# A change to a kernel

A Trainium2 kernel in raw Bass. Each change is traced through the code before it is run; then its result is given, and at the end why.

## The inputs

From the reference program:

~~~python
D_MODEL = 1024
BATCH = 1
SEQ = 512
DEPTH = 1
HEAD_DIM = 64
ROPE_THETA = 10000.0
EPS = 1e-6
GRID_W = 64
DIL_PAIRS = ((128, 1), (512, 4), (2048, 16))
N_GROUPS_A = len(DIL_PAIRS)
HEADS_PER_GROUP_A = 4
A_QBLOCK = 64
N_Q_HEADS_B = 8
N_KV_HEADS_B = 2
B_QBLOCK = 128
N_BRANCHES = 2
A_QKV_WIDTH = N_GROUPS_A * 3 * HEADS_PER_GROUP_A * HEAD_DIM
A_OUT_WIDTH = HEADS_PER_GROUP_A * HEAD_DIM
B_Q_WIDTH = N_Q_HEADS_B * HEAD_DIM
B_KV_WIDTH = 2 * N_KV_HEADS_B * HEAD_DIM
IN_WIDTH = A_QKV_WIDTH + B_Q_WIDTH + B_KV_WIDTH + N_BRANCHES * D_MODEL
N_EXPERTS = 64
N_EXPERT_GROUPS = 8
TOPK_GROUPS = 4
TOP_K = 8
EXPERT_FF = D_MODEL // 4
ROUTED_SCALE = 2.5
MOE_BLOCK = 128
kernel_name = 'hybrid_dilated_gqa2d_gated_moe_encoder'
_drawn_inputs = setup_inputs
def setup_inputs(seed: int = 0) -> dict:
    key = jax.random.key(seed)
    ks = jax.random.split(key, 20)
    def nrm(k, shape, scale):
        return jax.random.normal(k, shape, jnp.float32) * scale
    return {
        'x': nrm(ks[0], (BATCH, SEQ, D_MODEL), 1.0),
        'norm1_g': 1.0 + nrm(ks[1], (DEPTH, D_MODEL), 0.02),
        'w_in': nrm(ks[2], (DEPTH, D_MODEL, IN_WIDTH), D_MODEL ** -0.5),
        'q_norm_a': 1.0 + nrm(ks[3], (DEPTH, HEAD_DIM), 0.02),
        'k_norm_a': 1.0 + nrm(ks[4], (DEPTH, HEAD_DIM), 0.02),
        'q_norm_b': 1.0 + nrm(ks[5], (DEPTH, HEAD_DIM), 0.02),
        'k_norm_b': 1.0 + nrm(ks[6], (DEPTH, HEAD_DIM), 0.02),
        'w_branch_a': nrm(ks[7], (DEPTH, A_OUT_WIDTH, D_MODEL), A_OUT_WIDTH ** -0.5),
        'w_branch_b': nrm(ks[8], (DEPTH, B_Q_WIDTH, D_MODEL), B_Q_WIDTH ** -0.5),
        'w_out': nrm(ks[9], (DEPTH, D_MODEL, D_MODEL), D_MODEL ** -0.5),
        'norm2_g': 1.0 + nrm(ks[10], (DEPTH, D_MODEL), 0.02),
        'w_router': nrm(ks[11], (DEPTH, D_MODEL, N_EXPERTS), D_MODEL ** -0.5),
        'router_bias': nrm(ks[12], (DEPTH, N_EXPERTS), 0.01),
        'we_gate': nrm(ks[13], (DEPTH, N_EXPERTS, D_MODEL, EXPERT_FF), D_MODEL ** -0.5),
        'we_up': nrm(ks[14], (DEPTH, N_EXPERTS, D_MODEL, EXPERT_FF), D_MODEL ** -0.5),
        'we_down': nrm(ks[15], (DEPTH, N_EXPERTS, EXPERT_FF, D_MODEL), EXPERT_FF ** -0.5),
        'ws_gate': nrm(ks[16], (DEPTH, D_MODEL, EXPERT_FF), D_MODEL ** -0.5),
        'ws_up': nrm(ks[17], (DEPTH, D_MODEL, EXPERT_FF), D_MODEL ** -0.5),
        'ws_down': nrm(ks[18], (DEPTH, EXPERT_FF, D_MODEL), EXPERT_FF ** -0.5),
    }
def setup_inputs(seed=0):
    import zlib
    import numpy as np
    out = dict(_drawn_inputs(seed))
    spreads = {}
    factors = {'norm1_g': 2.899, 'k_norm_a': 3.505, 'q_norm_b': 8.0, 'k_norm_b': 3.285}
    for name, (base, spread) in spreads.items():
        noise = np.random.default_rng([zlib.crc32(name.encode()), seed]).standard_normal(out[name].shape)
        drawn = base * np.exp(spread * noise) if base else spread * noise
        out[name] = __import__('jax').numpy.asarray(drawn.astype(out[name].dtype))
    for name, factor in factors.items():
        out[name] = (out[name] * factor).astype(out[name].dtype)
    return out
~~~

## The kernel

This version passes the check below. Parts that the changes do not touch are left out, as marked.

~~~python
from contextlib import ExitStack
import numpy as np
import concourse.bass as bass
from concourse import mybir
F32 = mybir.dt.float32
F32R = mybir.dt.float32r
BF16 = mybir.dt.bfloat16
I32 = mybir.dt.int32
ALU = mybir.AluOpType
ACT = mybir.ActivationFunctionType
AXIS = mybir.AxisListType
P = 128
S, D = 512, 1024
T = S // P
K = D // P
HD = 64
HALF = 512
# ... lines 18 to 24 left out
E, FF = 64, D // 4
# ... lines 26 to 29 left out
CAP = 96
# ... lines 31 to 33 left out
SLOT = 3 * K * FF
QKV_CHUNKS = 6
L_GATE = QKV_CHUNKS
L_OUT = L_GATE + 4
# ... lines 38 to 43 left out
NPAIR = 18
# ... lines 45 to 48 left out
CHUNKS = [
    dict(norm=[(QA, 0, 4, 0, 1), (KA, 256, 4, 4, 1)], value=[], pairs=[0, 1, 2, 3]),
    dict(norm=[(QA, 256, 4, 0, 1)], value=[(0, 256, ("A", 0))], pairs=[4, 5]),
    dict(norm=[(KA, 0, 4, 0, 1)], value=[(256, 256, ("A", 1))], pairs=[6, 7]),
    dict(norm=[(QA, 0, 4, 0, 1), (KA, 256, 4, 4, 1)], value=[], pairs=[8, 9, 10, 11]),
    dict(norm=[(QB, 256, 4, 0, 1)], value=[(0, 256, ("A", 2))], pairs=[12, 13]),
    dict(norm=[(QB, 0, 4, 0, 1), (KB, 256, 2, 4, 2)], value=[(384, 128, ("B", 0))],
         pairs=[14, 15, 16, 17]),
]
def host_constants():
    tok = np.arange(S)
# ... lines 60 to 79 left out
    misc = np.concatenate([ident, below, slots, parts.reshape(P, T * 3), S + q], -1)
    return (np.ascontiguousarray(rope, np.float32), np.ascontiguousarray(masks, np.float32),
            np.ascontiguousarray(misc, np.float32))
class Expert:
    def __init__(self, c, i=None):
        self.c, self.i, self.buf = c, i, c % 3
        self.n = c if i is None else 3 * i + c
        self.third = c // 3 if i is None else i + c // 3
    def next(self, d):
        return Expert(self.c + d, self.i)
def wait_for(eng, sem, n):
    if not isinstance(n, int) or n > 0:
        eng.wait_ge(sem, n)
class Steps:
    def __init__(self, eng, sem):
        self.eng, self.sem, self.n, self.at = eng, sem, 0, 0
# ... lines 96 to 99 left out
    def wait(self):
        self.eng.wait_ge(self.sem, self.at + self.n)
def build(nc, a, out, xn2_rows, sum_rows):
    ctx = ExitStack()
    with ctx:
        def sb(name, words, dt=F32):
# ... lines 106 to 120 stand in the diff
        prob_t = sb("prob", 2 * (768 + 2 * HALF))
# ... lines 122 to 127 stand in the diff
        ps_t = ctx.enter_context(nc.psum_tensor("banks", [P, 8 * HALF], F32))
        def view(t, off, *shape):
            n = int(np.prod(shape))
            v = t[:, off:off + n]
            if len(shape) == 1:
                return v
            names = "abcd"[:len(shape)]
            return v.rearrange(f"p ({' '.join(names)}) -> p {' '.join(names)}",
                               **{c: s for c, s in zip(names[1:], shape[1:])})
        def bank(b, n=HALF, off=0):
            return ps_t[:, b * HALF + off:b * HALF + off + n]
        xs = view(xs_t, 0, T, D)
        x_high, x_low = view(x_high_t, 0, K, S), view(x_low_t, 0, K, S)
        w_high, w_low = view(w_high_t, 0, K, HALF), view(w_low_t, 0, K, HALF)
        chunk = view(ring, 0, K, HALF)
        wb_branch = view(ring, K * HALF, 4, HALF)
        wa_branch = view(tab_t, 0, 2, D)
        pairs = view(pairs_t, 0, NPAIR, S)
        merged = view(pairs_t, 0, T, D)
        x_full = view(pairs_t, T * D, K, S)
        x2T = view(pairs_t, T * D, K, S)
# ... lines 149 to 154 left out
        rope_raw = [view(pairs_t, i * T * HD, T, HD) for i in range(4)]
        prob = [view(prob_t, o, w) for o, w in ((0, 768), (768, HALF), (1280, HALF))]
        probT = [view(prob_t, o, w, P) for o, w in ((1792, 6), (2560, 4), (3072, 4))]
        xnorm = [view(prob_t, i * D, D) for i in range(2)]
        yT = view(work_t, 0, 6, S)
        squares = [view(work_t, i * HALF, 8, HD) for i in range(2)]
        normed = [view(work_t, (2 + i) * HALF, 8, HD) for i in range(2)]
        turned = [view(work_t, (4 + i) * HALF, 8, HD) for i in range(2)]
        rotated = [view(work_t, (6 + i) * HALF, 8, HD) for i in range(2)]
# ... lines 164 to 179 left out
        row_t = sb("gain_row", 4 * HD + E)
        eps_c = small_t[:, 100:101]
        first_root = small_t[:, 101:102]
        gated = [view(v_t, i * HALF, HALF) for i in range(2)]
        gatedB = [view(v_t, (2 + i) * HALF, HALF) for i in range(2)]
        xg = [view(v_t, i * D, D) for i in range(3)]
        xgT = [view(xT_t, i * D, K, P)[:, :, 0:CAP] for i in range(3)]
        h_s = view(xT_t, 3 * D, FF)
# ... lines 188 to 193 stand in the diff
            return ps_t[:, b * HALF:(b + 2) * HALF]
        logitsT = view(v_t, 0, S)
        scores = view(prob_t, 0, T, E)
        sel = view(prob_t, 256, T, E)
# ... lines 198 to 203 left out
        low = view(prob_t, 2304, T, E)
# ... lines 205 to 240 left out
        chunk_loaded = sem("chunk_loaded")
        wa_loaded = sem("branch_a_weights_loaded")
        wb_loaded = sem("branch_b_weights_loaded")
        w_high_ready = sem("w_high_ready")
        w_low_dve = sem("w_low_ready_dve")
        w_low_pool = sem("w_low_ready_pool")
# ... lines 247 to 268 left out
        normed_ready = sem("normed_ready")
# ... lines 270 to 272 left out
        pairs_ready = sem("pairs_ready")
# ... lines 274 to 306 left out
        index_ready = sem("index_ready")
        gu_done = sem("gate_up_done")
        silu_ready = sem("silu_ready")
        hid_ready = sem("hidden_ready")
# ... lines 311 to 316 stand in the diff
        gathered = [sem(f"gathered{i}") for i in range(3)]
        g_turned = sem("gathered_turned")
        gT_ready = sem("gatheredT_ready")
        scattered = [sem(f"scattered{i}") for i in range(3)]
# ... lines 321 to 340 left out
        wr_s = sb("w_router_s", K * E)
        wr = wr_s[:, :].rearrange("p (k e) -> p k e", k=K)
        xn2_t = xn2_rows.rearrange("(p t) d -> p t d", t=T)
        sum_t = sum_rows[0:S].rearrange("(p t) d -> p t d", t=T)
        def slot(load):
            return ring[:, (load % NSLOT) * SLOT:(load % NSLOT + 1) * SLOT]
        def high_of(eng, dst, src):
            return eng.copy(dst, src)
        def low_of(eng, dst, src, high):
            return eng.tensor_tensor(dst, src, high.bitcast(F32), ALU.subtract)
        def low_piece(n, k):
            if n == 0:
                return w_low_dve, k + 1
            if k % 2 == 0:
                return w_low_dve, K + K // 2 * (n - 1) + k // 2 + 1
            return w_low_pool, K // 2 * (n - 1) + k // 2 + 1
        def wait_split(eng, n):
            for k in (K - 2, K - 1):
                eng.wait_ge(*low_piece(n, k))
        def wait_chunk_used(eng, n, k):
            if k < K - 1:
                eng.wait_ge(piece_used, (K - 1) * n + k + 1)
            elif n < L_GATE:
                eng.wait_ge(proj_done, T * (n + 1))
            elif n < L_OUT:
                eng.wait_ge(gate_done, T * (n + 1 - L_GATE))
            else:
                eng.wait_ge(out_done, T * (n + 1 - L_OUT))
        def split_low(eng, waiter, n, pieces, done):
# ... lines 370 to 375 stand in the diff
        def expert_slot(ex):
            return (L_EXPERT + ex.c) % NSLOT
        def wait_expert(eng, ex):
            s = expert_slot(ex)
            eng.wait_ge(ring_loaded[s], per_slot[s] + 48 * (ex.third + 1))
        EXPERTS_IN_0 = sum((L_EXPERT + e) % NSLOT == 0 for e in range(E))
        def ffn_parts(s):
            w = ring[:, s * SLOT:(s + 1) * SLOT]
            return (w[:, 0:2 * K * FF].rearrange("p (s k f) -> p s k f", s=2, k=K),
                    w[:, 2 * K * FF:].rearrange("p (c d) -> p c d", c=2))
        NP = QKV_CHUNKS * T
# ... lines 387 to 395 left out
        block = ctx.enter_context(nc.Block())
        def further_blocks(eng, body):
            eng.wait_ge(more_counted, 1)
            count = eng.value_load(ov_list[0:1, 0:1], min_val=0, max_val=NOV)
            with eng.If(count > 0):
                eng.wait_ge(more_listed, 1)
                with eng.Fori(0, count) as j:
                    body(j, eng.value_load(ov_list[0:1, bass.ds(j + 1, 1)], min_val=0, max_val=E - 1))
        @block.sync
        def _(sp):
            for t in range(T):
# ... lines 407 to 410 left out
                if t == 2:
                    for dst, src in [
# ... lines 413 to 415 left out
                    ]:
                        sp.dma_start(dst, src).then_inc(row_loaded, 16)
            for n in range(L_SHARED):
                if n >= 1:
                    wait_split(sp, n - 1)
                if n == L_GATE + 1:
                    sp.wait_ge(pairs_turned, NP)
                    sp.dma_start(wa_branch, wba).then_inc(wa_loaded, 16)
                if n in (L_GATE + 1, L_GATE + 3):
                    half = (n - L_GATE) // 2
                    if half == 1:
                        sp.wait_ge(gate_done, 2 * T)
                    sp.dma_start(wb_branch, wbb[:, :, half * HALF:(half + 1) * HALF]).then_inc(wb_loaded, 16)
                if n < L_GATE:
                    src, c0 = w_in, n * HALF
                elif n < L_OUT:
                    half, br = divmod(n - L_GATE, 2)
                    src, c0 = w_in, GATE_COL0 + br * D + half * HALF
                else:
                    src, c0 = w_out, (n - L_OUT) * HALF
                sp.dma_start(chunk, src[:, :, c0:c0 + HALF]).then_inc(chunk_loaded, 16)
                if n == 0:
                    sp.dma_start(pairs_t[:, 0:4 * T * HD], a["rope"]).then_inc(rope_loaded, 16)
                if n == 1:
                    for dst, src in [
                        (mask_t[:, :], a["masks"]), (wr, w_router),
                        (g2c, a["norm2_g"].rearrange("o (p k) -> (o p) k", k=K)),
                    ]:
                        sp.dma_start(dst, src).then_inc(second_loaded, 16)
            def load(n, dst, src):
                sp.dma_start(dst, src).then_inc(ring_loaded[n % NSLOT], 16)
# ... lines 447 to 463 left out
            def pick(w, n):
                if isinstance(n, int):
# ... lines 466 to 477 left out
            sp.dma_start(sum_rows[S:S + CAP, :], xg[2][0:CAP]).then_inc(spare_stored, 16)
            store_stream(1)
            store_stream(2)
            load_expert(Expert(2), down_done, T)
            store_stream(3)
            load_expert(Expert(3), down_done, T + 1)
            with sp.Fori(0, LOOPS) as i:
                for j in range(3):
                    ex = Expert(LOOP0 + j, i)
                    load_expert(ex, down_done, ex.n + (T - 2))
            for c in range(LAST0, E):
                load_expert(Expert(c), down_done, c + T - 2)
            def further(j, e):
                sp.wait_ge(down_done, j + (E + T))
                w = ring[:, 0:SLOT]
                for i, name in enumerate(("we_gate", "we_up")):
                    sp.dma_start(w[:, i * K * FF:(i + 1) * K * FF],
                                 pick(a[name][0], e).rearrange("(p k) f -> p (k f)", k=K)
                                 ).then_inc(ring_loaded[0], 16)
                sp.dma_start(w[:, 2 * K * FF:], pick(a["we_down"][0], e).rearrange("(p c) d -> p (c d)", c=2)
# ... lines 498 to 503 left out
            sp.dma_start(out[0], sum_rows[0:S]).then_inc(out_stored, 16)
            sp.wait_ge(out_stored, 16)
        @block.scalar
        def _(act_e):
            act_e.wait_ge(ones_ready, 1)
            nc.scalar.activation(first_root, eps_c, ACT.Sqrt)
            for t in range(T + 1):
                if t < T:
                    act_e.wait_ge(x_loaded[t], 16)
                    nc.scalar.activation(junk1, xs[:, t, :], ACT.Square, accum_out=ssq[:, t:t + 1]).then_inc(act, 1)
                    act_e.wait_ge(act, t + 1)
                    nc.scalar.activation(std[:, t:t + 1], ssq[:, t:t + 1], ACT.Sqrt, bias=eps_c,
                                         scale=1.0 / D).then_inc(std1_ready, 1)
                if t >= 1:
                    act_e.wait_ge(xT_ready, t)
                    own = slice((t - 1) * P, t * P)
                    high_of(nc.scalar, x_high[:, :, own], x_full[:, :, own]).then_inc(x_high_ready, 1)
# ... lines 521 to 529 stand in the diff
                pr = CHUNKS[c]["pairs"]
                act_e.wait_ge(pairs_turned, m + 1)
                if m == 0:
                    act_e.wait_ge(tables_ready, 1)
                nc.scalar.copy(pairs[:, pr[0]:pr[0] + len(pr), t * P:(t + 1) * P],
                               bank(4 + m % 2, len(pr) * P).rearrange("p (j q) -> p j q", q=P)
                               ).then_inc(pairs_ready, 1)
            for m in range(NP):
                c, t = divmod(m, T)
                act_e.wait_ge(proj_done, m + 1)
                wait_for(act_e, sums_ready, m - 1)
                nc.scalar.activation(squares[m % 2], bank(m % 4).rearrange("p (h d) -> p h d", d=HD),
                                     ACT.Square).then_inc(squares_ready, 1)
                for c0, n, (br, g) in CHUNKS[c]["value"]:
                    dst = vA[:, t, g, :] if br == "A" else vB[:, t, :]
                    nc.scalar.copy(dst, bank(m % 4, n, c0))
                act_e.wait_ge(sums_ready, m + 1)
                wait_for(act_e, normed_ready, m - 1)
                nc.scalar.activation(hstd[m % 2], hss[m % 2], ACT.Sqrt, bias=eps_c,
# ... lines 549 to 558 stand in the diff
                    wait_for(act_e, probs_turned, n - 2)
                    nc.scalar.activation(prob[i], prob[i] if a_unit else bank(1 + i), ACT.Exp, bias=neg_max[i],
                                         accum_out=den[i]).then_inc(probs_ready, 1)
                if n >= 1:
                    m = n - 1
                    act_e.wait_ge(probs_turned, m + 1)
                    wait_for(act_e, pv_done, m - 2)
# ... lines 566 to 568 left out
            for m in range(NM):
                act_e.wait_ge(gate_done, m + 1)
                wait_for(act_e, product_ready, m - 1)
                nc.scalar.activation(gated[m % 2], bank(4 + 2 * (m % 2)), ACT.Sigmoid).then_inc(gated_ready, 1)
                if m % T == T - 2:
                    split_high(L_GATE + m // T + 1)
            for t in range(T):
                act_e.wait_ge(merged_turned, t + 1)
                for h in range(2):
                    ins = high_of(nc.scalar, x_high[:, 4 * h:4 * h + 4, t * P:(t + 1) * P],
# ... lines 579 to 581 left out
            for t in range(T):
                act_e.wait_ge(h_ready, T + t + 1)
                nc.scalar.activation(junk2, xs[:, t, :], ACT.Square, accum_out=ssq2[:, t:t + 1]).then_inc(act, 1)
                act_e.wait_ge(act, T + t + 1)
                nc.scalar.activation(std2[:, t:t + 1], ssq2[:, t:t + 1], ACT.Sqrt, bias=eps_c,
                                     scale=1.0 / D).then_inc(std2_ready, 1)
            def silu(u, m=CAP):
                act_e.wait_ge(gu_done, u + 1)
                wait_for(act_e, hid_ready, u)
                nc.scalar.activation(act_s[0:m], bank(2, FF)[0:m], ACT.Silu).then_inc(silu_ready, 1)
            def scale_rows(ex):
                act_e.wait_ge(down_done, ex.n + (T + 1))
                act_e.wait_ge(w_ready, ex.n + 1)
                wait_for(act_e, scattered[ex.buf], 16 * ex.third)
# ... lines 596 to 598 left out
            act_e.wait_ge(router_done, T)
            nc.scalar.copy(logitsT[0:E], bank(7)[0:E]).then_inc(logitsT_ready, 1)
            act_e.wait_ge(logits_done, 1)
            for i in range(2):
                act_e.wait_ge(xn2_stored[i], 16 * (T // 2))
            nc.scalar.activation(scores, bank(6, T * E).rearrange("p (t e) -> p t e", e=E),
# ... lines 605 to 622 stand in the diff
                act_e.wait_ge(down_done, j + (E + T + 1))
                nc.scalar.activation(y_s[0][0:CAP], bank2(4)[0:CAP], ACT.Copy,
                                     scale=w_b[0:CAP, 0:1]).then_inc(y_scaled, 1)
            further_blocks(act_e, further)
        @block.vector
        def _(v):
            step = Steps(v, dve)
            nc.vector.memset(ones_t[:, :], 1.0)
            nc.vector.memset(eps_c, EPS).then_inc(ones_ready, 1)
# ... lines 632 to 640 left out
            def store_turned(t, src0, gain, dst):
                for h in range(2):
                    ins = nc.vector.tensor_tensor(
                        dst[:, 4 * h:4 * h + 4, t * P:(t + 1) * P],
# ... lines 645 to 650 left out
            for t in range(T + 2):
# ... lines 652 to 661 left out
                if t >= 2:
                    v.wait_ge(x_high_ready, t - 1)
                    own = slice((t - 2) * P, (t - 1) * P)
                    low_of(nc.vector, x_low[:, :, own], x_full[:, :, own], x_high[:, :, own]).then_inc(x_low_ready, 1)
            split_low(nc.vector, v, 0, range(K), w_low_dve)
            for m in range(NP):
# ... lines 668 to 675 left out
                nc.vector.tensor_tensor(normed[b], bank(m % 4).rearrange("p (h d) -> p h d", d=HD),
                                        spread(hrstd[b], 8, HD), ALU.mult).then_inc(normed_ready, 1)
                v.wait_ge(normed_ready, m + 1)
# ... lines 679 to 681 left out
                for kind, c0, n, o0, copies in CHUNKS[c]["norm"]:
                    blocks = 1 if kind in (QA, KA) else 2
                    hw = HD // (2 * blocks)
                    src = normed[b][:, c0 // HD:c0 // HD + n, :].rearrange("p h (b s x) -> p h b s x", b=blocks, s=2)
                    tab = sing[kind][:, t, :].rearrange("p (b s x) -> p b s x", b=blocks, s=2)
                    for cp in range(copies):
                        dst = turned[b][:, o0 + cp:o0 + cp + copies * (n - 1) + 1:copies, :].rearrange(
                            "p h (b s x) -> p h b s x", b=blocks, s=2)
                        for s_ in range(2):
                            if blocks == 1:
                                last = nc.vector.tensor_tensor(
                                    dst[:, :, 0, s_, :], src[:, :, 0, 1 - s_, :],
                                    tab[:, 0, s_, :].unsqueeze(1).to_broadcast([P, n, hw]), ALU.mult)
                            else:
                                last = nc.vector.tensor_tensor(
                                    dst[:, :, :, s_, :], src[:, :, :, 1 - s_, :],
                                    tab[:, :, s_, :].unsqueeze(1).to_broadcast([P, n, blocks, hw]), ALU.mult)
                    heads = o0 + n * copies
                step.done(last)
                step.wait()
# ... lines 702 to 710 stand in the diff
                    v.wait_ge(scores_done, n + 1)
                    if br == "A":
                        wait_for(v, probs_turned, n - 2)
                        if n == 0:
                            v.wait_ge(second_loaded, 16 * 3)
                        nc.vector.tensor_tensor_reduce(
                            out=prob[0][:, 0:HALF], in0=bank(0), in1=band[:, (3 - t) * P:(7 - t) * P],
                            scale=1.0, scalar=-3.0e38, op0=ALU.add, op1=ALU.max, accum_out=pmax[0])
                        step.done(nc.vector.tensor_tensor_reduce(
                            out=prob[0][:, HALF:768], in0=bank(1, 256), in1=strided_mask,
# ... lines 721 to 748 left out
            for m in range(NM):
                hb, t = divmod(m, T)
                half, br = divmod(hb, 2)
                v.wait_ge(gated_ready, m + 1)
                if br == 0:
                    dst = merged[:, t, half * HALF:(half + 1) * HALF]
                else:
                    i = half * T + t
                    wait_for(v, merged_ready, i - 1)
                    dst = gatedB[i % 2]
                nc.vector.tensor_tensor(dst, gated[m % 2], bank(5 + 2 * (m % 2)), ALU.mult).then_inc(product_ready, 1)
                if t == T - 2:
                    split_low(nc.vector, v, L_GATE + hb + 1, range(0, K, 2), w_low_dve)
            def merged_low(t):
                v.wait_ge(m_high_ready, t + 1)
                for h in range(2):
                    ks, own = slice(4 * h, 4 * h + 4), slice(t * P, (t + 1) * P)
                    ins = low_of(nc.vector, x_low[:, ks, own],
                                 bank(2 * (t % 2) + h).rearrange("p (j q) -> p j q", q=P), x_high[:, ks, own])
                ins.then_inc(mT_ready, 1)
            def residual(half, t):
                o = half * T + t
                v.wait_ge(out_done, o + 1)
                x_part = xs[:, t, half * HALF:(half + 1) * HALF]
# ... lines 773 to 775 left out
            for t in range(T):
                if t == T - 1:
                    split_low(nc.vector, v, L_OUT + 1, range(0, K, 2), w_low_dve)
# ... lines 779 to 872 left out
            def product(u, m=CAP):
                v.wait_ge(silu_ready, u + 1)
                wait_for(v, hid_turned, u)
                nc.vector.tensor_tensor(h_s[0:m], act_s[0:m], bank(2, FF, FF)[0:m], ALU.mult).then_inc(hid_ready, 1)
            def store_hidT(u, m=CAP):
                v.wait_ge(hid_turned, u + 1)
                wait_for(v, down_done, u)
                nc.vector.tensor_copy(hT_s[:, :, 0:m], bank(3, FF).rearrange("p (c q) -> p c q", q=P)[:, :, 0:m]
                                      ).then_inc(hidT_ready, 1)
            def add_shared(u):
                v.wait_ge(down_done, u + 1)
                nc.vector.tensor_tensor(xs[:, u, :], xs[:, u, :], bank2(4), ALU.add).then_inc(shared_added, 1)
            product(0, P)
            store_hidT(0, P)
# ... lines 887 to 889 left out
            store_hidT(1, P)
# ... lines 891 to 894 left out
            store_hidT(2, P)
# ... lines 896 to 923 left out
            store_hidT(3, P)
            def store_gT(ex):
                v.wait_ge(g_turned, ex.n + 1)
                wait_for(v, gu_done, ex.n + (T - 2))
# ... lines 928 to 948 left out
                step.wait()
                step.done(nc.vector.scalar_tensor_tensor(out=more_f, in0=cnt, scalar=float(CAP * q), in1=more_f,
                                                         op0=ALU.is_gt, op1=ALU.add))
            step.wait()
# ... lines 953 to 962 stand in the diff
                slot_weight(ex)
                product(ex.n + T)
                if ahead:
                    store_places(ex.next(AHEAD))
# ... lines 967 to 973 left out
            store_hidT(T + E - 1)
# ... lines 975 to 999 left out
            def further(j, e):
# ... lines 1001 to 1021 left out
                store_hidT(j + (E + T))
# ... lines 1023 to 1030 left out
        def _(g):
# ... lines 1032 to 1047 left out
            for m in range(NP):
                c, t = divmod(m, T)
                b = m % 2
                g.wait_ge(normed_ready, m + 1)
                wait_for(g, pairs_turned, m - 1)
                for kind, c0, n, o0, copies in CHUNKS[c]["norm"]:
                    for cp in range(copies):
                        last = nc.gpsimd.tensor_tensor(
                            rotated[b][:, o0 + cp:o0 + cp + copies * (n - 1) + 1:copies, :],
                            normed[b][:, c0 // HD:c0 // HD + n, :],
                            cosg[kind][:, t, :].unsqueeze(1).to_broadcast([P, n, HD]), ALU.mult)
                last.then_inc(cos_done, 1)
                if t == T - 2:
                    split_low(nc.gpsimd, g, c + 1, range(1, K, 2), w_low_pool)
            for m in range(NM):
                hb, t = divmod(m, T)
                half, br = divmod(hb, 2)
                if br == 1:
                    g.wait_ge(product_ready, m + 1)
                    part = merged[:, t, half * HALF:(half + 1) * HALF]
                    nc.gpsimd.tensor_tensor(part, part, gatedB[(half * T + t) % 2], ALU.add).then_inc(merged_ready, 1)
                if t == T - 2:
                    split_low(nc.gpsimd, g, L_GATE + hb + 1, range(1, K, 2), w_low_pool)
            split_low(nc.gpsimd, g, L_OUT + 1, range(1, K, 2), w_low_pool)
# ... lines 1072 to 1080 left out
            last_token, last_row = g.to_reg(S - 1), g.to_reg(S + CAP - 1)
# ... lines 1082 to 1092 left out
            def scatter(ex):
# ... lines 1094 to 1098 left out
                if isinstance(ex.n, int) and ex.n == 0:
# ... lines 1100 to 1106 left out
                    out=sum_rows[:, :],
                    out_offset=bass.IndirectOffsetOnAxis(ap=dst_b[0:CAP, ex.buf:ex.buf + 1], axis=0),
                    in_=y_s[ex.buf][0:CAP], in_offset=None,
                    bounds_check=last_row, oob_is_err=True, compute_op=ALU.add).then_inc(scattered[ex.buf], 16)
            for c in range(4):
# ... lines 1112 to 1129 stand in the diff
            def further(j, e):
                g.wait_ge(ov_indexed, j + 1)
                g.sem_inc(pool_waited, 1)
                nc.gpsimd.indirect_dma_start(
                    out=xg[0][0:CAP], out_offset=None, in_=xn2_rows[:, :],
# ... lines 1135 to 1145 left out
        def _(pe):
            mm, turn_to = nc.tensor.matmul, nc.tensor.transpose
            pe.wait_ge(ones_ready, 1)
            def turn_rows(rows, b0, m=P):
                for k in range(K):
                    ins = turn_to(bank(b0 + k // 4, m, (k % 4) * P), rows[0:m, k:D:K], ident[0:m, 0:m])
                return ins
            pe.wait_ge(first_loaded, 16 * 2)
            for t in range(T):
# ... lines 1155 to 1157 left out
                if t == 1:
                    pe.wait_ge(row_loaded, 16 * 5)
                    mm(bank(7, 4 * HD + E), ones_t[0:1, :], row_t[0:1, :], start=True, stop=True).then_inc(gains_ps, 1)
            def turn_pairs(m):
                c, t = divmod(m, T)
                pe.wait_ge(rotated_ready, m + 1)
                wait_for(pe, pairs_ready, m - 1)
                if m == 0:
                    pe.wait_ge(gains_ready, 1)
                flat = rotated[m % 2].rearrange("p h d -> p (h d)")
                for j in range(len(CHUNKS[c]["pairs"])):
                    ins = turn_to(bank(4 + m % 2, P, j * P), flat[:, j * P:(j + 1) * P], ident)
                ins.then_inc(pairs_turned, 1)
            def project(dst, n, t):
                own = slice(t * P, (t + 1) * P)
                for k in range(K):
                    if t == 0:
                        pe.wait_ge(*low_piece(n, k))
                    mm(dst, x_high[:, k, own], w_high[:, k, :], start=(k == 0), stop=False)
                    mm(dst, x_high[:, k, own], w_low[:, k, :], start=False, stop=False)
                    ins = mm(dst, x_low[:, k, own], w_high[:, k, :], start=False, stop=(k == K - 1))
# ... lines 1179 to 1181 left out
            for m in range(NP):
                c, t = divmod(m, T)
                if m == 0:
                    pe.wait_ge(x_low_ready, T)
                wait_for(pe, normed_ready, m - 3)
# ... lines 1187 to 1193 stand in the diff
                r = HD * (h % 2)
                b0 = (0, 2, 3)[n % 3]
                rows = slice(r, r + HD)
                own = slice(t * P, (t + 1) * P)
                if br == "A":
                    mm(bank(b0), pairs[rows, q_pair(0, h), own], pairs[rows, k_pair(0, h), :], start=True, stop=True)
                    for g in (1, 2):
                        ins = mm(bank(b0 + 1, P, (g - 1) * P), pairs[rows, q_pair(g, h), own],
                                 pairs[rows, k_pair(g, h), own], start=True, stop=True)
                else:
                    ins = mm(bank(b0), pairs[rows, PAIR_QB + h // 2, own],
                             pairs[rows, PAIR_KB + h // (HB // HKV), :], start=True, stop=True)
                ins.then_inc(scores_done, 1)
# ... lines 1207 to 1215 left out
            def weigh(n):
# ... lines 1217 to 1224 left out
                hs = slice(h * HD, (h + 1) * HD)
# ... lines 1226 to 1228 left out
                    kv = h // (HB // HKV)
                    vals = [vB[:, u, kv * HD:(kv + 1) * HD] for u in range(T)]
                r = HD * (h % 2)
                for j, val in enumerate(vals):
# ... lines 1233 to 1240 stand in the diff
                    score(n + 2)
                if n < NU:
                    turn_probs(n)
                if n >= 1:
                    weigh(n - 1)
            for m in range(NM):
                hb, t = divmod(m, T)
                half, br = divmod(hb, 2)
                wait_for(pe, product_ready, m - 1)
                bg = 4 + 2 * (m % 2)
                own = slice(t * P, (t + 1) * P)
                if m == 0:
                    project(bank(bg), L_GATE, 0)
# ... lines 1254 to 1256 left out
                if br == 1 and t == 0:
                    pe.wait_ge(wb_loaded, 16 * (half + 1))
                js = range(0, 2) if br == 0 else range(2, 6)
                for j in js:
                    w = wa_branch[:, j, half * HALF:(half + 1) * HALF] if br == 0 else wb_branch[:, j - 2, :]
                    ins = mm(bank(bg + 1), yT[:, j, own], w, start=(j == js[0]), stop=(j == js[-1]))
                if m > 0:
                    ins = project(bank(bg), L_GATE + hb, t)
# ... lines 1265 to 1269 left out
            def project_out(half, t):
                o = half * T + t
                pe.wait_ge(mT_ready, t + 1)
                wait_for(pe, h_ready, o - 2)
                project(bank(4 + o % 3), L_OUT + half, t).then_inc(out_done, 1)
# ... lines 1275 to 1278 left out
            def router(t):
# ... lines 1280 to 1282 left out
                for k in range(K):
                    ins = mm(bank(7, P, t * P)[0:E], wr[:, k, :], x2T[:, k, t * P:(t + 1) * P],
# ... lines 1285 to 1299 left out
            def gate_up(u, lhs, s, m=CAP):
                wait_for(pe, hid_ready, u)
                w, _ = ffn_parts(s)
                for k in range(K):
                    ins = mm(bank(2)[0:m].rearrange("p (s f) -> p s f", s=2), lhs(k), w[:, :, k, :],
                             start=(k == 0), stop=(k == K - 1))
                ins.then_inc(gu_done, 1)
            def turn_hidden(u, m=CAP):
                pe.wait_ge(hid_ready, u + 1)
                wait_for(pe, hidT_ready, u)
                for c in range(2):
                    ins = turn_to(bank(3, m, c * P), h_s[0:m, c:FF:2], ident[0:m, 0:m])
                ins.then_inc(hid_turned, 1)
            def down(u, s, m=CAP):
                pe.wait_ge(hidT_ready, u + 1)
                _, w = ffn_parts(s)
                for half in range(2):
                    for c in range(2):
                        ins = mm(bank(4 + half)[0:m], hT_s[:, c, 0:m], w[:, c, half * HALF:(half + 1) * HALF],
                                 start=(c == 0), stop=(c == 1))
                ins.then_inc(down_done, 1)
            def place(ex):
                pe.wait_ge(onehot_ready, ex.n + 1)
                wait_for(pe, parts_summed, ex.n)
                for t in range(T):
                    ins = mm(bank(6, 6)[0:CAP], onehot[ex.buf][:, t, :], moving_flat[:, t, bass.ds(ex.n * 6, 6)],
                             start=(t == 0), stop=(t == T - 1))
                ins.then_inc(placed_done, 1)
# ... lines 1328 to 1331 left out
            def shared_down(u):
                wait_for(pe, shared_added, u)
                down(u, s, P)
# ... lines 1335 to 1350 left out
            for t in range(T):
                mm(bank(7, E, t * E), below_b, maskb[:, t, :], start=True, stop=(t == 0))
                for q in range(t):
                    mm(bank(7, E, t * E), ones_b, maskb[:, q, :], start=False, stop=(q == t - 1))
            for t in range(T):
                ins = mm(bank(7, E, T * E), ones_b, maskb[:, t, :], start=(t == 0), stop=(t == T - 1))
# ... lines 1357 to 1360 left out
            place(Expert(0))
            place(Expert(1))
            shared_down(2)
            place(Expert(2))
# ... lines 1365 to 1369 left out
            def expert_gate_up(ex):
                wait_expert(pe, ex)
                pe.wait_ge(gT_ready, ex.n + 1)
                gate_up(ex.n + T, lambda k: xgT[ex.buf][:, k, :], expert_slot(ex))
            def expert_down(ex):
                if isinstance(ex.n, int) and ex.n == 0:
# ... lines 1376 to 1382 stand in the diff
            expert_gate_up(Expert(0))
            place(Expert(3))
            place(Expert(AHEAD))
            def turn(ex):
                if ex.i is not None or ex.c + 1 < E:
                    turn_gathered(ex.next(1))
                turn_hidden(ex.n + (T - 1))
                expert_gate_up(ex)
                if ex.i is not None or ex.c + AHEAD < E:
                    place(ex.next(AHEAD))
                expert_down(ex.next(-1))
# ... lines 1394 to 1402 left out
            def further(j, e):
                pe.wait_ge(ov_onehot, j + 1)
                for t in range(T):
                    ins = mm(bank(6, 6)[0:CAP], onehot[0][:, t, :], moving_flat[:, t, bass.ds(e * 6, 6)],
# ... lines 1407 to 1415 left out
                down(j + (E + T), 0)
# ... lines 1417 to 1420 left out
def kernel(**inputs):
# ... lines 1422 to 1429 left out
    out = nc.dram_tensor("out", (1, S, D), F32, kind="ExternalOutput").ap()
    xn2_rows = nc.dram_tensor("xn2_rows", (S, D), F32, kind="Internal").ap()
    sum_rows = nc.dram_tensor("sum_rows", (S + CAP, D), F32, kind="Internal").ap()
# ... lines 1433 to 1435 left out
~~~

## The check

Each version is built for the chip and then run in the instruction-level simulator with its race detector on. The run must end, and the outputs must be finite and agree with the reference within bounds. A version can fail by a data race, a semaphore race, a deadlock, NaN or inf, wrong values, a read of memory that it has not written, or a refusal by the build. The simulator fills memory that was never written with NaN and refuses most reads of bytes that still belong to an earlier tile. The race detector takes semaphore waits and drains, with what follows from them, as order. Queue order serves between TensorE's matmuls and transposes, except in the row-tile case below; on another engine it does not order a compute instruction's write after an earlier compute instruction's read, whatever the distance. It also counts as data races, when nothing orders them, two engines on one PSUM bank and 32-partition quadrant, reads included; two matmuls from different row tiles of one tiling mode into one bank and quadrant; and two Pool instructions in which different Q7 cores both read or both write the same 16 partitions, the cores being counted from each operand's start partition. A wait on an engine's compute instruction covers its earlier compute instructions. Most reads of SBUF or PSUM bytes last written under another tensor's name are refused, padding included.

## Change 1, to the kernel above

~~~diff
--- before.py
+++ after.py
@@ -106,15 +106,17 @@
             return ctx.enter_context(nc.sbuf_tensor(name, [P, words], dt))
         def sem(name):
             return ctx.enter_context(nc.semaphore(name))
-        with ExitStack() as front:
-            def split_part(name):
-                return front.enter_context(nc.sbuf_tensor(name, [P, K * HALF], F32R))
-            front.enter_context(nc.sbuf_tensor("loaded_chunk_place", [P, SLOT], F32))
-            w_high_t, w_low_t, x_low_t, x_high_t = (split_part(n) for n in ("w_high", "w_low", "x_low", "x_high"))
+        with ExitStack() as under:
+            def place(name, words, dt=F32R):
+                return under.enter_context(nc.sbuf_tensor(name, [P, words], dt))
+            place("loaded_chunk_place", SLOT, F32)
+            w_high_t, w_low_t, x_low_t, x_high_t = (place(n, K * HALF) for n in ("w_high", "w_low", "x_low", "x_high"))
+            place("merged_place", T * D, F32)
+            down_high_t, down_low_t = (place(n, 2 * D) for n in ("down_high", "down_low"))
         ring = sb("ring", NSLOT * SLOT)
         xT_t = sb("xT", K * S)
+        pairs_t = sb("pairs", NPAIR * S)
         xs_t = sb("xs", T * D)
-        pairs_t = sb("pairs", NPAIR * S)
         v_t = sb("v", 3 * T * 256 + T * 128)
         mask_t = sb("masks", 9 * P)
         tab_t = sb("tables", 8 * T * HD)
@@ -122,6 +124,7 @@
         work_t = sb("work", 8 * HALF)
         misc_t = sb("misc", 3 * P + T * 3 + 1)
         ones_t = sb("ones", P)
+        hid_high_t, hid_low_t = sb("hidden_high", 2 * P, F32R), sb("hidden_low", 2 * P, F32R)
         bf_t = sb("consts_bf", 2 * P, BF16)
         small_t = sb("small", 256)
         gain_t = sb("gains", 4 * HD + E)
@@ -188,6 +191,8 @@
         act_s = view(xT_t, 3 * D + FF, FF)
         hT_s = view(xT_t, 3 * D + 2 * FF, 2, P)
         y_s = [view(pairs_t, i * D, D) for i in range(3)]
+        down_high, down_low = view(down_high_t, 0, 2, D), view(down_low_t, 0, 2, D)
+        hid_high, hid_low = view(hid_high_t, 0, 2, P), view(hid_low_t, 0, 2, P)
         junk1 = view(work_t, 0, D)
         junk2 = view(v_t, 2 * D, D)
         def bank2(b):
@@ -311,6 +316,10 @@
         hid_turned = sem("hidden_turned")
         hidT_ready = sem("hiddenT_ready")
         down_done = sem("down_done")
+        down_high_ready = sem("down_high_ready")
+        down_low_dve = sem("down_low_ready_dve")
+        down_low_pool = sem("down_low_ready_pool")
+        hid_high_ready = sem("hidden_high_ready")
         shared_added = sem("shared_added")
         w_ready = sem("slot_weight_ready")
         y_scaled = sem("y_scaled")
@@ -370,6 +379,10 @@
             for k in pieces:
                 waiter.wait_ge(w_high_ready, K * n + k + 1)
                 low_of(eng, w_low[:, k, :], chunk[:, k, :], w_high[:, k, :]).then_inc(done, 1)
+        def split_down_low(eng, waiter, ex, c, done):
+            waiter.wait_ge(down_high_ready, ex.n + 1)
+            _, w = ffn_parts(expert_slot(ex))
+            low_of(eng, down_low[:, c, :], w[:, c, :], down_high[:, c, :]).then_inc(done, 1)
         per_slot = [3 * 16 if L_SHARED % NSLOT == i else 0 for i in range(NSLOT)]
         def wait_load(eng, n):
             eng.wait_ge(ring_loaded[n % NSLOT], per_slot[n % NSLOT])
@@ -521,9 +534,11 @@
             def split_high(n):
                 act_e.wait_ge(chunk_loaded, 16 * (n + 1))
                 for k in range(K):
-                    if n >= 1:
-                        wait_chunk_used(act_e, n - 1, k)
-                    high_of(nc.scalar, w_high[:, k, :], chunk[:, k, :]).then_inc(w_high_ready, 1)
+                    high_piece(n, k)
+            def high_piece(n, k):
+                if n >= 1:
+                    wait_chunk_used(act_e, n - 1, k)
+                high_of(nc.scalar, w_high[:, k, :], chunk[:, k, :]).then_inc(w_high_ready, 1)
             split_high(0)
             def store_pairs(m):
                 c, t = divmod(m, T)
@@ -549,10 +564,15 @@
                                      scale=1.0 / HD).then_inc(hstd_ready, 1)
                 if m >= 1:
                     store_pairs(m - 1)
-                if t == T - 2:
+                if t == T - 2 and c + 1 < QKV_CHUNKS:
                     split_high(c + 1)
+            nc.scalar.activation(first_root, eps_c, ACT.Exp)
             store_pairs(NP - 1)
             for n in range(NU + 1):
+                if n == 3:
+                    act_e.wait_ge(chunk_loaded, 16 * (L_GATE + 1))
+                if 3 <= n < 3 + K:
+                    high_piece(L_GATE, n - 3)
                 if n < NU:
                     a_unit, i = n % 3 == 0, n % 3
                     act_e.wait_ge(max_ready, n + 1)
@@ -605,18 +625,32 @@
                                  ACT.Sigmoid).then_inc(scores_ready, 1)
             for u in range(1, T):
                 silu(u, P)
+            def split_down_high(ex):
+                wait_expert(act_e, ex)
+                if isinstance(ex.n, int) and ex.n == 0:
+                    act_e.wait_ge(gu_done, T)
+                else:
+                    act_e.wait_ge(down_done, ex.n + T)
+                _, w = ffn_parts(expert_slot(ex))
+                high_of(nc.scalar, down_high, w).then_inc(down_high_ready, 1)
             silu(T)
+            split_down_high(Expert(0))
             for c in range(1, LOOP0):
                 silu(T + c)
                 scale_rows(Expert(c - 1))
+                if c < E - 1:
+                    split_down_high(Expert(c))
             with act_e.Fori(0, LOOPS) as i:
                 for j in range(3):
                     ex = Expert(LOOP0 + j, i)
                     silu(ex.n + T)
                     scale_rows(ex.next(-1))
+                    split_down_high(ex)
             for c in range(LAST0, E):
                 silu(T + c)
                 scale_rows(Expert(c - 1))
+                if c < E - 1:
+                    split_down_high(Expert(c))
             scale_rows(Expert(E - 1))
             def further(j, e):
                 silu(j + (E + T))
@@ -702,9 +736,11 @@
                 v.wait_ge(cos_done, m + 1)
                 nc.vector.tensor_tensor(rotated[b][:, 0:heads, :], rotated[b][:, 0:heads, :],
                                         turned[b][:, 0:heads, :], ALU.add).then_inc(rotated_ready, 1)
-                if t == T - 2:
+                if t == T - 2 and c + 1 < QKV_CHUNKS:
                     split_low(nc.vector, v, c + 1, range(0, K, 2), w_low_dve)
             for n in range(NU + 3):
+                if 5 <= n < 5 + K and n % 2:
+                    split_low(nc.vector, v, L_GATE, [n - 5], w_low_dve)
                 if n < NU:
                     br, t, h = UNITS[n]
                     i = n % 3
@@ -953,10 +989,21 @@
             step.done(nc.vector.tensor_reduce(ov_num, more_f, AXIS.X, ALU.add))
             step.wait()
             nc.vector.tensor_copy(ov_list[:, 0:1], ov_num).then_inc(more_counted, 1)
+            def store_hidT_parts(ex):
+                u = ex.n + T
+                v.wait_ge(hid_turned, u + 1)
+                wait_for(v, down_done, u)
+                turned_rows = bank(3, FF).rearrange("p (c q) -> p c q", q=P)[:, :, 0:CAP]
+                high_of_dve(hid_high[:, :, 0:CAP], turned_rows).then_inc(hid_high_ready, 1)
+                v.wait_ge(hid_high_ready, ex.n + 1)
+                low_of(nc.vector, hid_low[:, :, 0:CAP], turned_rows, hid_high[:, :, 0:CAP]).then_inc(hidT_ready, 1)
+            def high_of_dve(dst, src):
+                return nc.vector.tensor_copy(dst, src)
             def turn(ex):
                 if ex.i is not None or ex.c + 1 < E:
                     store_gT(ex.next(1))
-                store_hidT(ex.n + (T - 1))
+                store_hidT_parts(ex.next(-1))
+                split_down_low(nc.vector, v, ex.next(-1), 0, down_low_dve)
                 ahead = ex.i is not None or ex.c + AHEAD < E
                 if ahead:
                     one_hot(ex.next(AHEAD))
@@ -1112,18 +1159,23 @@
                 if c == 2:
                     g.wait_ge(spare_stored, 16)
                 gather(Expert(c))
+            split_down_low(nc.gpsimd, g, Expert(0), 1, down_low_pool)
             for c in range(1, LOOP0):
                 gather(Expert(c + 3))
                 scatter(Expert(c - 1))
+                split_down_low(nc.gpsimd, g, Expert(c), 1, down_low_pool)
             with g.Fori(0, LOOPS) as i:
                 for j in range(3):
                     ex = Expert(LOOP0 + j, i)
                     gather(ex.next(3))
                     scatter(ex.next(-1))
+                    split_down_low(nc.gpsimd, g, ex, 1, down_low_pool)
             for c in range(LAST0, E):
                 if c + 3 < E:
                     gather(Expert(c + 3))
                 scatter(Expert(c - 1))
+                if c < E - 1:
+                    split_down_low(nc.gpsimd, g, Expert(c), 1, down_low_pool)
             scatter(Expert(E - 1))
             last_expert = Expert(E - 1)
             g.wait_ge(scattered[last_expert.buf], 16 * (last_expert.third + 1))
@@ -1187,7 +1239,6 @@
                 project(bank(m % 4), c, t).then_inc(proj_done, 1)
                 if m >= 1:
                     turn_pairs(m - 1)
-            turn_pairs(NP - 1)
             def score(n):
                 br, t, h = UNITS[n]
                 wait_for(pe, probs_ready, n - 2)
@@ -1233,8 +1284,11 @@
                     ins = mm(bank(7 if br == "A" else 6, P)[r:r + HD], val, probT[n % 3][:, j, :],
                              start=(j == 0), stop=(j == len(vals) - 1))
                 ins.then_inc(pv_done, 1)
+            pe.wait_ge(pairs_ready, NP - T)
+            pe.wait_ge(normed_ready, NP - 2)
+            score(0)
+            turn_pairs(NP - 1)
             pe.wait_ge(pairs_ready, NP)
-            score(0)
             score(1)
             for n in range(NU + 1):
                 if n + 2 < NU:
@@ -1376,7 +1430,20 @@
                     pe.wait_ge(shared_added, T)
                 else:
                     pe.wait_ge(y_scaled, ex.n)
-                down(ex.n + T, expert_slot(ex))
+                if isinstance(ex.n, int) and ex.n == E - 1:
+                    down(ex.n + T, expert_slot(ex))
+                    return
+                pe.wait_ge(hidT_ready, ex.n + (T + 1))
+                pe.wait_ge(down_low_dve, ex.n + 1)
+                pe.wait_ge(down_low_pool, ex.n + 1)
+                for half in range(2):
+                    dst, cols = bank(4 + half)[0:CAP], slice(half * HALF, (half + 1) * HALF)
+                    for c in range(2):
+                        high, low = hid_high[:, c, 0:CAP], hid_low[:, c, 0:CAP]
+                        mm(dst, high, down_high[:, c, cols], start=(c == 0), stop=False)
+                        mm(dst, high, down_low[:, c, cols], start=False, stop=False)
+                        ins = mm(dst, low, down_high[:, c, cols], start=False, stop=(c == 1))
+                ins.then_inc(down_done, 1)
             turn_gathered(Expert(0))
             shared_down(3)
             turn_gathered(Expert(1))
~~~

### Trace

1. The hunks, in order.
- Allocation: `under` adds `merged_place`, `down_high` and `down_low` below `ring`. `pairs_t` moves ahead of `xs_t`.
- New `hid_high_t` and `hid_low_t`, 256 words each.
- New views `down_high`, `down_low`, `hid_high`, `hid_low`, and four semaphores.
- New `split_down_low`, reading the ring and writing `down_low`.
- ACT: `high_piece` is split out of `split_high`. The call in the QKV loop gains `and c + 1 < QKV_CHUNKS`. An early Exp writes `first_root`. The pieces of chunk L_GATE move into the unit loop at n = 3 to 10.
- ACT expert phase: `split_down_high`.
- DVE: the same guard in its QKV loop. L_GATE's even pieces go at n = 5, 7, 9, 11.
- DVE expert phase: `store_hidT_parts` and `split_down_low` with c = 0.
- Pool expert phase: `split_down_low` with c = 1.
- PE: `score(0)` moves before `turn_pairs(NP - 1)`, with two new waits. `expert_down` becomes three matmuls per c.

2. Allocation, in words. SLOT = 3·8·256 = 6144 and K·HALF = 4096. `w_high` is at 6144, `w_low` at 10240, `x_low` at 14336, `x_high` at 18432, `merged_place` at 22528, `down_high` at 26624 and `down_low` at 28672, ending at 30720. NSLOT's line is left out. With three slots `ring` ends at 18432, `xT` at 22528 and `pairs` at 31744. Then `merged` is 22528 to 26624, and `x2T` is 26624 to 30720, exactly the two down buffers. `y_s` lies in 22528 to 25600, clear of them. The intended overlay is therefore consistent.

3. Space. Growth is 512 words, or 2048 bytes. The printed allocations with three slots: 31744 + xs 4096 + v 3584 + masks 1152 + tables 2048 + prob 3584 + work 4096 + misc 397 + ones 128 + hidden 512 + bf 128 + small 256 + gains 320 + gain_row 320 + router 512 = 52877 words, or 211508 bytes. The Trainium skill's SBUF page gives about 208 KiB usable, so about 1,300 bytes remain. Allocations in left-out lines could change that, so the total cannot be formed. This remains a small open risk of refusal.

4. `score(0)` moved. It writes banks 0 and 1, whose last projections are m = 20 and m = 21. Does `pe.wait_ge(normed_ready, NP - 2)`, that is 22, cover their readers? DVE's normed m = 21 is covered directly. ACT's value copy for m = 21 precedes its hstd activation on ACT. The wait for that activation should sit in the left-out lines 668 to 675, and `hrstd` depends on it. Pairs: `pairs_ready` ≥ 20 covers chunks 0 to 4. Group A needs pairs 0 to 11, from chunks 0 to 3. The row ranges of 64 and of 128 belong to different tiling modes. The move itself shows no fault.

5. L_GATE's split, by engine. L_GATE = 6, T = 4, NP = 24, K = 8. Before the change, ACT ran `split_high(6)` at m = 22, inside the QKV loop. Now the guard `c + 1 < QKV_CHUNKS` is false at c = 5, so ACT leaves that loop having run `split_high` for chunks 0 to 5. `w_high_ready` stands at 48. The next increments come from `high_piece(L_GATE, n - 3)` at n = 3 and after.

6. Who still waits for chunk 6 inside the QKV loop? DVE's call received the guard. Pool's loop is in printed lines and in no hunk:
`if t == T - 2:` / `split_low(nc.gpsimd, g, c + 1, range(1, K, 2), w_low_pool)`.
At m = 22, c = 5 and t = 2 = T - 2, so Pool calls `split_low` with n = 6 and pieces 1, 3, 5, 7. Its first line is `waiter.wait_ge(w_high_ready, K * n + k + 1)` with `waiter` = g: 8·6 + 1 + 1 = 50. Pool stops there with the count at 48 at most, until ACT has done pieces 0 and 1 at n = 3 and n = 4.

7. Can ACT reach n = 3 while Pool is stopped? After the loop ACT runs `store_pairs(NP - 1)`, which has `act_e.wait_ge(pairs_turned, m + 1)` with m = 23, so 24. The 24th increment is `turn_pairs(23)` on PE. That has `pe.wait_ge(rotated_ready, m + 1)`, again 24. DVE gives the 24th `rotated_ready` after `v.wait_ge(cos_done, m + 1)`, so `cos_done` ≥ 24. Pool increments `cos_done` for m = 23 with `last.then_inc(cos_done, 1)` in its iteration m = 23, after the `split_low` of m = 22 in program order. `cos_done` stays at 23.

8. Is there a way out of the ring? Pool takes its stream in order; the wait blocks its queue, and the skill's PSUM page calls the GpSimdE queue strict FIFO. `w_high_ready` is incremented only by ACT's `high_piece` in the printed code. `score(0)` ahead of `turn_pairs(23)` can let unit 0 be scored, but ACT sits at `store_pairs(23)` before any unit. The cycle is closed: Pool waits for ACT's `w_high_ready` 50, ACT for PE's `pairs_turned` 24, PE for DVE's `rotated_ready` 24, DVE for Pool's `cos_done` 24. It does not depend on timing.

9. Early trips for contrast. At m = 2, c = 0: ACT runs `split_high(1)` in its iteration 2, which gives 16, and Pool asks for 8 + 2 = 10. At m = 18, c = 4: the guard is 5 < 6, ACT gives 48, and Pool's last piece asks for 40 + 8 = 48. Only the last chunk's trip is broken.

10. DVE's pieces: k = 0, 2, 4, 6 at n = 5, 7, 9, 11 follow ACT's n = 3 + k, two units earlier. Odd k were left to Pool, whose place for them did not move. That is step 6 again, seen from the other side.

11. The expert phase, briefly. `down_high` for expert 0 waits for `gu_done` ≥ T, after the shared experts' reads of `x2T`. Later experts wait for `down_done` ≥ n + T, the previous expert's down. Pool's and DVE's low pieces wait for `down_high_ready`. PE waits for both lows and `hidT_ready`. `hid_high` is rewritten after `wait_for(v, down_done, u)`. The operands are SBUF writes by ACT, DVE and Pool, with Pool reading only SBUF. No printed line shows a fault, and the run does not get this far.

12. Weighing. The space question in step 3 is possible but rests on unseen lines. The four-engine cycle in steps 6 to 8 is certain on every schedule and comes before any changed expert code. No earlier changed access shows a race. The forecast is a hang at the end of the QKV phase, with Pool standing at `w_high_ready` ≥ 50.

Verdict before the run: it deadlocks (chance of passing: 3 in 100).

### Result

The version deadlocked.

~~~text
DeadlockException: Deadlock detected!
simulate(): machine quiescent with 19 timeline(s) still parked — deadlock:
  core 0 I-1729: parked on SemWait { wait: SyncWait { sync_type: semaphore, id: 139, ant_name: Some("cos_done"), wait_mode: sem_ge_imm, wait_value: Some(24), wait_reg: None }, receive_overhead_ns: 7 }
  core 0 I-3171: parked on SemWait { wait: SyncWait { sync_type: semaphore, id: 111, ant_name: Some("w_high_ready"), wait_mode: sem_ge_imm, wait_value: Some(50), wait_reg: None }, receive_overhead_ns: 35 }
  core 0 I-4381: parked on SemWait { wait: SyncWait { sync_type: semaphore, id: 140, ant_name: Some("rotated_ready"), wait_mode: sem_ge_imm, wait_value: Some(24), wait_reg: None }, receive_overhead_ns: 12 }
  core 0 I-598: parked on SemWait { wait: SyncWait { sync_type: semaphore, id: 141, ant_name: Some("pairs_turned"), wait_mode: sem_ge_imm, wait_value: Some(24), wait_reg: None }, receive_overhead_ns: 8 }
[cut]
~~~

## Trying a fix

Steps 6 to 8 found this fault. The message shows their four waits: Pool's `w_high_ready` at 50, DVE's `cos_done` at 24, PE's `rotated_ready` at 24 and ACT's `pairs_turned` at 24. Pool's L_GATE pieces must follow its iteration m = 23. The rest of the message is cut.

~~~diff
--- before.py
+++ after.py
@@ -1105,6 +1105,7 @@
                             cosg[kind][:, t, :].unsqueeze(1).to_broadcast([P, n, HD]), ALU.mult)
                 last.then_inc(cos_done, 1)
-                if t == T - 2:
+                if t == T - 2 and c + 1 < QKV_CHUNKS:
                     split_low(nc.gpsimd, g, c + 1, range(1, K, 2), w_low_pool)
+            split_low(nc.gpsimd, g, L_GATE, range(1, K, 2), w_low_pool)
             for m in range(NM):
                 hb, t = divmod(m, T)
~~~

Pool now signals the 24th `cos_done` before it waits for `w_high_ready` 50, so ACT can leave `store_pairs(NP - 1)` and reach its pieces. `w_low_pool` still ends L_GATE at 24, the count that `low_piece(6, 7)` asks for. Reuse of `w_low` stays ordered by ACT's `wait_chunk_used`. The build accepted the space. The main risk is a fault in the expert phase that the hang hid, since its gather and scatter lines are partly left out. Chance of passing: 82 in 100.

The patched version passed the check.

The pass confirms that the cycle is gone and that no second fault showed in the expert phase; the patched version was not run on a chip. The patch cures the fault and gives up no part of the change. The two edited lines were run together only.

## Why change 1 failed

A wait placed ahead of an increment in one queue must not need work that itself waits, through other engines, for that increment. The code's wait values decide the case. In the passing kernel, ACT's `split_high(6)` at m = 22 supplied the pieces before it entered `store_pairs(NP - 1)`.

A chip would hang as well: the skill's hang page names unsatisfiable waits as a cause, and Pool's queue is strict FIFO, as step 8 says (not run).

The trace in hindsight. The forecast before the run was right. Step 6 decided it, by asking who still waits for chunk 6 inside the loop; steps 7 and 8 close the cycle, and all three hold. Recounted: 48 increments given by the end of the loop, `cos_done` held at 23, 52877 words or 211508 bytes.

Steps 2 and 3 assume three slots, since NSLOT's line is left out. Step 4 leans on left-out DVE lines for the wait on `hstd`. The run settles that the version was built and simulated, so the space doubt of step 3 is closed. The patched version's pass bears out steps 4 and 11 in the simulator only.

To carry over. When a producer's work on one chunk is moved past a loop, check every engine that consumes that chunk inside the loop. Compare the value it awaits with the increments given by then, and see which of its later increments the producer needs, directly or through other engines, before it supplies the chunk. The consumer's wait must follow those increments in its queue. A wait that holds back none of them may stay where it is.
